# Late expert loop: the high half of the weighted activations is rounded on the Scalar engine, and the low half is interleaved with the accumulator additions on the Vector engine

A Trainium2 kernel in raw Bass, reviewed for correctness before it was run.

## The reference

~~~python
import math
import jax, jax.numpy as jnp
from jax import lax
import numpy as np
D_MODEL = 1024
BATCH = 1
SEQ = 512
DEPTH = 1
CHUNK = 64
D_MIX = D_MODEL
D_POOL = D_MIX // 2
D_LRU = D_MIX - D_POOL
POOL_WINDOWS = (2, 4, 8, 16)
POOL_GROUPS = len(POOL_WINDOWS)
POOL_GW = D_POOL // POOL_GROUPS
LRU_HEADS = 8
LRU_HD = D_LRU // LRU_HEADS
CONV_W = 4
LRU_C = 8.0
PEER_HEADS = 8
PEER_NKEYS = 128
PEER_N = PEER_NKEYS * PEER_NKEYS
PEER_DKEY = 256
PEER_TOPK = 16
PEER_BLOCK = 128
LN_EPS = 1e-5
ALPHA = (2.0 * DEPTH) ** 0.25
BETA = (8.0 * DEPTH) ** -0.25
kernel_name = "hybrid_pool_rglru_peer_deepnorm_adaln"
def layer_norm(x, g, b):
    xf = x.astype(jnp.float32)
    mu = jnp.mean(xf, axis=-1, keepdims=True)
    var = jnp.mean(jnp.square(xf - mu), axis=-1, keepdims=True)
    y = (xf - mu) * lax.rsqrt(var + LN_EPS)
    return (y * g.astype(jnp.float32) + b.astype(jnp.float32)).astype(x.dtype)
def pool_mixer(p, w_grp, scale):
    B, S, _ = p.shape
    pf = p.astype(jnp.float32).reshape(B, S, POOL_GROUPS, POOL_GW)
    cs = jnp.cumsum(pf, axis=1)
    count = jnp.arange(1, S + 1, dtype=jnp.float32)
    outs = []
    for g, w in enumerate(POOL_WINDOWS):
        cg = cs[:, :, g]
        lag = jnp.pad(cg[:, :S - w], ((0, 0), (w, 0), (0, 0)))
        mean = (cg - lag) / jnp.minimum(count, float(w))[None, :, None]
        outs.append(mean - pf[:, :, g])
    y = jnp.stack(outs, axis=2).astype(p.dtype)
    y = jnp.einsum('bsgi,gij->bsgj', y, w_grp).reshape(B, S, D_POOL)
    return y * scale
def _lin_rec_combine(left, right):
    a1, b1 = left
    a2, b2 = right
    return a1 * a2, a2 * b1 + b2
def rglru_mixer(xr, yg, conv_w, conv_b, wa, ba, wx, bx, lam):
    B, S, _ = xr.shape
    xc = lax.conv_general_dilated(xr, conv_w, window_strides=(1,), padding=((CONV_W - 1, 0),),
                                  dimension_numbers=('NWC', 'WIO', 'NWC'),
                                  feature_group_count=D_LRU) + conv_b
    xh = xc.reshape(B, S, LRU_HEADS, LRU_HD)
    r = jax.nn.sigmoid(jnp.einsum('bshi,hij->bshj', xh, wa) + ba).reshape(B, S, D_LRU)
    i = jax.nn.sigmoid(jnp.einsum('bshi,hij->bshj', xh, wx) + bx).reshape(B, S, D_LRU)
    log_a = -LRU_C * jax.nn.softplus(-lam.astype(jnp.float32)) * r.astype(jnp.float32)
    a = jnp.exp(log_a)
    b = jnp.sqrt(-jnp.expm1(2.0 * log_a)) * (i * xc).astype(jnp.float32)
    _, h = lax.associative_scan(_lin_rec_combine, (a, b), axis=1)
    return h.astype(xr.dtype) * jax.nn.gelu(yg)
def peer(h, w_q, k1, k2, u, v):
    B, S, D = h.shape
    T = B * S
    half = PEER_DKEY // 2
    hf = h.reshape(T, D)
    q = (hf @ w_q).reshape(T, PEER_HEADS, PEER_DKEY).astype(jnp.float32)
    q = (q - jnp.mean(q, -1, keepdims=True)) * lax.rsqrt(jnp.var(q, -1, keepdims=True) + LN_EPS)
    s1 = jnp.einsum('thd,nd->thn', q[..., :half], k1.astype(jnp.float32))
    s2 = jnp.einsum('thd,nd->thn', q[..., half:], k2.astype(jnp.float32))
    v1, i1 = lax.top_k(s1, PEER_TOPK)
    v2, i2 = lax.top_k(s2, PEER_TOPK)
    cand = (v1[..., :, None] + v2[..., None, :]).reshape(T, PEER_HEADS, PEER_TOPK * PEER_TOPK)
    vs, j = lax.top_k(cand, PEER_TOPK)
    e = (jnp.take_along_axis(i1, j // PEER_TOPK, axis=-1) * PEER_NKEYS
         + jnp.take_along_axis(i2, j % PEER_TOPK, axis=-1))
    g = jax.nn.softmax(vs, axis=-1).astype(h.dtype)
    nb = T // PEER_BLOCK
    hk = PEER_HEADS * PEER_TOPK
    xb_all = hf.reshape(nb, PEER_BLOCK, D)
    eb_all = e.reshape(nb, PEER_BLOCK, hk)
    gb_all = g.reshape(nb, PEER_BLOCK, hk)
    def block(args):
        xb, eb, gb = args
        act = jax.nn.gelu(jnp.einsum('td,tkd->tk', xb, u[eb]))
        return jnp.einsum('tk,tkd->td', gb * act, v[eb])
    out = lax.map(block, (xb_all, eb_all, gb_all))
    return out.reshape(B, S, D)
def setup_inputs(seed: int = 0) -> dict:
    key = jax.random.key(seed)
    ks = jax.random.split(key, 32)
    f32 = jnp.float32
    D = D_MODEL
    L = DEPTH
    def nrm(k, shape, s):
        return jax.random.normal(k, shape, f32) * s
    gate_slots = jnp.repeat(jnp.array([0.0, 0.0, 1.0, 0.0, 0.0, 1.0], f32), D)
    a_c = jax.random.uniform(ks[15], (L, D_LRU), f32, 0.9, 0.999)
    a0 = a_c ** (1.0 / LRU_C)
    return {
        "x": nrm(ks[0], (BATCH, SEQ, D), 1.0),
        "c": nrm(ks[1], (BATCH, D), 1.0),
        "ln0_g": 1.0 + nrm(ks[2], (D,), 0.02),
        "ln0_b": nrm(ks[3], (D,), 0.02),
        "ada_w": nrm(ks[4], (L, D, 6 * D), 0.2 * D ** -0.5),
        "ada_b": gate_slots + nrm(ks[5], (L, 6 * D), 0.02),
        "w_in": nrm(ks[6], (L, D, D_POOL + 2 * D_LRU), D ** -0.5),
        "pool_w": nrm(ks[7], (L, POOL_GROUPS, POOL_GW, POOL_GW), POOL_GW ** -0.5),
        "pool_scale": 1.0 + nrm(ks[8], (L, D_POOL), 0.02),
        "conv_w": nrm(ks[9], (L, CONV_W, 1, D_LRU), CONV_W ** -0.5),
        "conv_b": nrm(ks[10], (L, D_LRU), 0.02),
        "lru_wa": nrm(ks[11], (L, LRU_HEADS, LRU_HD, LRU_HD), LRU_HD ** -0.5),
        "lru_ba": nrm(ks[12], (L, LRU_HEADS, LRU_HD), 0.02),
        "lru_wx": nrm(ks[13], (L, LRU_HEADS, LRU_HD, LRU_HD), LRU_HD ** -0.5),
        "lru_bx": nrm(ks[14], (L, LRU_HEADS, LRU_HD), 0.02),
        "lru_lambda": jnp.log(a0) - jnp.log1p(-a0),
        "w_out": nrm(ks[16], (L, D_MIX, D), BETA * D_MIX ** -0.5),
        "ln1_g": 1.0 + nrm(ks[17], (L, D), 0.02),
        "ln1_b": nrm(ks[18], (L, D), 0.02),
        "peer_wq": nrm(ks[19], (L, D, PEER_HEADS * PEER_DKEY), D ** -0.5),
        "peer_k1": nrm(ks[20], (L, PEER_NKEYS, PEER_DKEY // 2), (PEER_DKEY // 2) ** -0.5),
        "peer_k2": nrm(ks[21], (L, PEER_NKEYS, PEER_DKEY // 2), (PEER_DKEY // 2) ** -0.5),
        "peer_u": nrm(ks[22], (L, PEER_N, D), D ** -0.5),
        "peer_v": nrm(ks[23], (L, PEER_N, D), BETA),
        "ln2_g": 1.0 + nrm(ks[24], (L, D), 0.02),
        "ln2_b": nrm(ks[25], (L, D), 0.02),
    }
def reference(x, c, ln0_g, ln0_b, ada_w, ada_b, w_in, pool_w, pool_scale, conv_w, conv_b,
              lru_wa, lru_ba, lru_wx, lru_bx, lru_lambda, w_out, ln1_g, ln1_b,
              peer_wq, peer_k1, peer_k2, peer_u, peer_v, ln2_g, ln2_b):
    x = layer_norm(x, ln0_g, ln0_b)
    cond = jax.nn.silu(c)
    for l in range(DEPTH):
        mod = cond @ ada_w[l] + ada_b[l]
        sh1, sc1, g1, sh2, sc2, g2 = [m[:, None, :] for m in jnp.split(mod, 6, axis=-1)]
        h = x * (1.0 + sc1) + sh1
        z = h @ w_in[l]
        zp = z[..., :D_POOL]
        zx = z[..., D_POOL:D_POOL + D_LRU]
        zg = z[..., D_POOL + D_LRU:]
        y_pool = pool_mixer(zp, pool_w[l], pool_scale[l])
        y_lru = rglru_mixer(zx, zg, conv_w[l], conv_b[l], lru_wa[l], lru_ba[l],
                            lru_wx[l], lru_bx[l], lru_lambda[l])
        y = jnp.concatenate([y_pool, y_lru], axis=-1) @ w_out[l]
        x = layer_norm(ALPHA * x + g1 * y, ln1_g[l], ln1_b[l])
        h = x * (1.0 + sc2) + sh2
        y = peer(h, peer_wq[l], peer_k1[l], peer_k2[l], peer_u[l], peer_v[l])
        x = layer_norm(ALPHA * x + g2 * y, ln2_g[l], ln2_b[l])
    return x
_drawn_inputs = setup_inputs
def setup_inputs(seed=0):
    import zlib
    import numpy as np
    out = dict(_drawn_inputs(seed))
    spreads = {}
    factors = {'lru_ba': 19.445, 'lru_bx': 5.725, 'ln2_g': 8.167, 'ln2_b': 8.021, 'pool_scale': 2.791}
    for name, (base, spread) in spreads.items():
        noise = np.random.default_rng([zlib.crc32(name.encode()), seed]).standard_normal(out[name].shape)
        drawn = base * np.exp(spread * noise) if base else spread * noise
        out[name] = __import__('jax').numpy.asarray(drawn.astype(out[name].dtype))
    for name, factor in factors.items():
        out[name] = (out[name] * factor).astype(out[name].dtype)
    return out
~~~

## The kernel before

This version passed the check below.

Parts that the change does not touch are left out, as marked.

~~~python
from contextlib import ExitStack
import concourse.bass as bass
from concourse import mybir
from concourse.alu_op_type import AluOpType as ALU
F32 = mybir.dt.float32
F32R = mybir.dt.float32r
F16 = mybir.dt.float16
U32 = mybir.dt.uint32
ACT = mybir.ActivationFunctionType
AX = mybir.AxisListType
P = 128
D = 1024
KD = D // P
S = 512
TB = S // P
NMOD = 6
WINDOWS = (2, 4, 8, 16)
NG = len(WINDOWS)
CONV_W = 4
H = 8
DK = 256
NK = 128
K = 16
PICKS = H * K
CHUNK_C = 512
PIECES = ([("ada", j) for j in range(4)] + [("win", 1), ("ada", 4), ("ada", 5), ("win", 0), ("ada", 6), ("ada", 7)]
          + [("win", 2), ("ada", 8), ("ada", 9), ("wout", 0), ("wout", 1), ("ada", 10)]
          + [("wq", 0), ("ada", 11), ("wq", 1), ("wq", 2), ("wq", 3)])
GATE_PIECES = (4, 5, 10, 11)
SLOTS = 4
SLOT_OF = [n % SLOTS for n in range(len(PIECES) - 5)] + [0, 3, 1, 2, 3]
CAND_A = 4 * K
CAND = CAND_A + (K - 4) * 4
LN_EPS = 1e-5
ALPHA = 2.0 ** 0.25
LRU_C = 8.0
DROPPED = -3.0e38
PAD_P = max(WINDOWS)
PAD_C = 4
NT = NK
GT = 2
RT = 2 * GT
OUTS = 2 * TB
NGROUP = NT // GT
LAST = NGROUP - GT
TOK = 2
PAIRS = 4
BATCH = PAIRS * TOK
BUFS = 4
STAGE_T = 64
NST = S // STAGE_T
T_TURN, T_RANK, T_SCATTER, T_STORE = 26, 28, 4 * TB, 20
T_EARLY = T_RANK + T_SCATTER + T_STORE
GATE_UP = 2.0 ** 15
COLS = {}
# ... lines 56 to 61 left out
NCOLS = _n
ROWS = ("ln0_g", "ln0_b", "ln1_g", "ln1_b", "ln2_g", "ln2_b", "gate1_b", "gate2_b")
FIN_POOL = 3
BANKS_X = (2, 3, 4, 5)
BANKS_H = (4, 5, 0, 1)
NZ = 12
Y_BANKS = 6
BANKS_RANK = (7, 1)
BANKS_SCATTER = (7, 6)
AT_SCORES = (6, 12)
AT_EXP = 24
C_ID, C_IOTA, C_ONE, C_MEAN, C_EPS, C_CNT = 0, P, 2 * P, 3 * P, 3 * P + 1, 3 * P + 2
NCONST = C_CNT + NG * PAD_P
class Chain:
    def __init__(self, eng, sem, reg=None, per=0):
        self.eng, self.sem, self.reg, self.per, self.n = eng, sem, reg, per, 0
    def link(self, ins):
        ins.then_inc(self.sem, 1)
        self.n += 1
        self.eng.wait_ge(self.sem, self.n if self.reg is None else self.reg * self.per + self.n)
def build(nc, x, cols, rows, consts, ada_w, w_in, w_out, wq, pool_w, wa, wx, k1t, k2t, ut, v, out):
    ctx = ExitStack()
    with ctx:
        def sb(name, shape, dt=F32):
            return ctx.enter_context(nc.sbuf_tensor(name, shape, dt))
        def sem(name):
            return ctx.enter_context(nc.semaphore(name))
        gates = nc.dram_tensor("gates_dram", [NT // 2, P, NST, 2 * STAGE_T], F32, kind="Internal").ap()
        early = nc.dram_tensor("early_dram", [T_EARLY, P, S], F32, kind="Internal").ap()
        bank = [ctx.enter_context(nc.psum_tensor(f"bank{i}", [P, 512], F32)) for i in range(8)]
# ... lines 92 to 109 left out
        ARENA = 23552
        wbuf = before.enter_context(nc.sbuf_tensor("wbuf", [P, SLOTS * KD * CHUNK_C], F32))
        arena = before.enter_context(nc.sbuf_tensor("arena", [P, ARENA], F32))
# ... lines 113 to 129 left out
        inv_count = cst[:, C_CNT:C_CNT + NG * PAD_P].rearrange("p (g w) -> p g w", g=NG)
        def vec(name, j=None):
            a, b = COLS[name]
            return col[:, a:b] if j is None else col[:, a + j:a + j + 1]
# ... lines 134 to 155 left out
        AFTER_Z = (8192 + 5120)
# ... lines 157 to 206 left out
        s_hhi, s_hlo, s_uhi, s_ulo, s_vhi, s_vlo, s_whi, s_wlo, s_keyof = (
            sem(n) for n in ("h_hi_ready", "h_lo_ready", "u_hi_ready", "u_lo_ready", "v_hi_ready", "v_lo_ready",
                             "weighted_hi_ready", "weighted_lo_ready", "key_table_ready"))
        s_amm, s_act, s_w, s_vmm, s_acc, s_zacc, s_fsd, s_frs, s_fnorm, s_fing = (
            sem(n) for n in ("expert_summed", "expert_gelu", "expert_weighted", "value_summed", "value_added",
                             "acc_zeroed", "final_sd_ready", "final_scale_ready", "final_normalised", "final_times_gain"))
# ... lines 213 to 247 left out
        def _(sp):
            for tb in range(TB):
                sp.dma_start(xt[:, tb, :], x[tb * P:(tb + 1) * P, :]).then_inc(s_x[tb], 16)
            for n, (name, j) in enumerate(PIECES):
                slot = SLOT_OF[n]
                if (name, j) in (("win", 0), ("wq", 3)):
                    sp.wait_ge(s_hlo, KD if name == "win" else 2 * KD)
                if slot in SLOT_OF[:n]:
                    sp.wait_ge(*used_up(max(m for m in range(n) if SLOT_OF[m] == slot)))
# ... lines 257 to 303 left out
            def load_group(i, r):
                g = i * RT + r
                if not isinstance(i, int) or T_EARLY + GT + 1 + g + RT < NT:
                    load_u(i, T_EARLY + GT + 1 + r)
                for j in range(GT):
                    s = (GT * (r + 1) + j) % RT
                    tile = i * (GT * RT) + (GT * (r + 1) + j)
                    if not isinstance(i, int) or tile + RT < NT:
                        sp.wait_ge(s_vlo, tile + 1)
                        sp.dma_start(v_raw[:, s:s + 1, :], v[bass.ds(tile + RT, 1)].rearrange("a p n -> p a n")
                                     ).then_inc(s_v[s], 16)
                s, pair = (r + 1) % RT, i * RT + (r + 1)
                if not isinstance(i, int) or pair + RT < NGROUP:
                    sp.wait_ge(s_w, i * (GT * RT) + (GT * (r + 1) + 1))
                    sp.dma_start(early_in[:, s:s + 1, :], early[bass.ds(pair + RT, 1)].rearrange("a p n -> p a n")
                                 ).then_inc(s_early[s], 16)
                if not isinstance(i, int) or pair + 2 < NGROUP:
                    sp.wait_ge(s_w, i * (GT * RT) + (GT * (r + 1) + 2))
                    sp.dma_start(gate_in[:, s % 2:s % 2 + 1].rearrange("p a b j t -> p a (b j t)"),
                                 gates[bass.ds(pair + 2, 1)].rearrange("a p b n -> p a (b n)")
                                 ).then_inc(s_g[s % 2], 16)
            for s in range(GT):
                sp.wait_ge(s_vlo, s + 1)
                sp.dma_start(v_raw[:, s, :], v[RT + s]).then_inc(s_v[s], 16)
            sp.wait_ge(s_w, 1)
            sp.dma_start(early_in[:, 0, :], early[RT]).then_inc(s_early[0], 16)
            sp.wait_ge(s_w, GT)
            sp.dma_start(gate_in[:, 0], gates[2].rearrange("p b (j t) -> p b j t", j=2)).then_inc(s_g[0], 16)
            for r in range(RT):
# ... lines 333 to 343 left out
        def _(pool):
# ... lines 345 to 359 left out
            def affine(nth, n):
# ... lines 361 to 364 left out
                if n < TB:
                    pool.tensor_tensor(xt[:, tb, :], xt[:, tb, :], row_g[:, :], ALU.mult).then_inc(s_x0mul, 1)
                else:
                    pool.wait_ge(s_x0mul, TB * nth + tb + 1)
                    pool.tensor_tensor(xt[:, tb, :], xt[:, tb, :], row_b[:, :], ALU.add).then_inc(s_x0, 1)
# ... lines 370 to 429 left out
            for n in range(T_EARLY - T_STORE - 1, T_EARLY):
# ... lines 431 to 433 left out
                split_u(0, GT + n)
            with pool.Fori(0, NT // RT - 1) as i:
                for c in range(GT, GT + RT):
                    split_v(c % RT, i * RT + c)
            for n in range(NT - GT, NT):
                split_v(n % RT, n)
            pool.wait_ge(s_rows, 96)
# ... lines 441 to 446 left out
        def _(act):
# ... lines 448 to 464 left out
            def hi_weights(n):
                if n < NZ:
                    wait_piece(act, "win", win_order[n // 4])
                    if n >= 2:
                        act.wait_ge(s_zmm, n - 1)
                else:
                    m = n - NZ
                    act.wait_ge(s_centre, m // 2 + 1)
                    if m >= 2:
                        act.wait_ge(s_qmm, m - 1)
                act.activation(u_hi[:, n % 2], weights(n), ACT.Copy).then_inc(s_wthi, 1)
            root_of_variance(0)
            hi_weights(0)
# ... lines 478 to 480 left out
            for n in range(12):
                dst = (zx[:, n % 4, PAD_C:], zp[:, n % 4, PAD_P:], zg[:, n % 4, :])[n // 4]
                act.wait_ge(s_zmm, n + 1)
                act.activation(dst, bank[n % 2][:, :], ACT.Copy).then_inc(s_zev, 1)
                if n + 2 < NZ:
                    hi_weights(n + 2)
# ... lines 487 to 493 left out
            for g in range(NG):
                act.wait_ge(s_poolmm, g + 1)
                act.activation(yT[:, g, :], bank[(6, 0)[g % 2]][:, :], ACT.Copy, scale=vec("pool_scale", g)
                               ).then_inc(s_poolev, 1)
            act.wait_ge(s_decay, 1)
# ... lines 499 to 507 left out
            root_of_variance(1)
            def queries(i, par, h, first):
                if not first:
                    act.wait_ge(s_smm, h - 1)
                for half in range(2):
                    act.wait_ge(s_qmm, h * 2 + (half + 1))
                    act.activation(qT[:, par, half, :], bank[half][:, :], ACT.Copy)
                    act.activation(sq[:, par, half, :], bank[half][:, :], ACT.Square).then_inc(s_qev, 1)
                    if h + 1 < H:
# ... lines 517 to 520 left out
            modulate(1, BANKS_H, scale2, bias2)
            def scores(par, h, first):
                act.wait_ge(s_smm, h + 1)
                if not first:
                    act.wait_ge(s_routed, h - 1)
                for b in range(2):
                    act.activation(s_all[:, par, 2 * b:2 * b + 2, :],
                                   bank[(2, 5)[par] + b][:, :].rearrange("p (t n) -> p t n", t=2), ACT.Copy
                                   ).then_inc(s_sev, 1)
            def hi_u(i, c):
                act.wait_ge(s_u[c % RT], i * 16 + 16 * (c // RT + 1))
                if c >= GT or not isinstance(i, int):
                    act.wait_ge(s_amm, i * RT + (c - (GT - 1)))
                act.activation(u_hi[:, c % GT], u_raw[:, c % RT], ACT.Copy).then_inc(s_uhi, 1)
            def early_gelu(i, c, banks):
                act.wait_ge(s_amm, i * RT + (c + 1))
                if c >= GT or not isinstance(i, int):
                    act.wait_ge(s_spill[c % GT], i * 32 + 16 * (c // GT))
                act.activation(gelu_out[:, c % GT, :], bank[banks[c % GT]][:, :], ACT.Gelu_apprx_tanh
# ... lines 540 to 547 left out
            for h in range(2, H):
                queries(0, h % 2, h, False)
                behind = 1 if h < H // 2 else 2
                if h not in (H // 2, H - 1):
                    scores((h - behind) % 2, h - behind, h - behind < 2)
            hi_u(0, 0)
# ... lines 554 to 564 left out
            for n, (dst, scale) in enumerate(((i1T, 1.0), (i2T, 1.0), (wT[:, 0:S // 2], GATE_UP),
                                              (wT[:, S // 2:], GATE_UP))):
                act.wait_ge(s_scmm, n + 1)
                src_at = slice(0, S) if n < 2 else slice((n - 2) * S // 2, (n - 1) * S // 2)
                made = bank[n][:, src_at]
                if n < 2:
                    made = made.rearrange("p (b t) -> p b t", t=BATCH)
                act.activation(dst, made, ACT.Copy, scale=scale).then_inc(s_scev, 1)
            for n in range(T_TURN, T_RANK):
                early_gelu(0, n, BANKS_SCATTER)
            with act.Fori(0, TB) as i:
                for s in range(RT):
                    b = s // 2
                    if s % 2 == 0:
                        act.wait_ge(s_stage[b], i * 16 + 16)
                    for q in range(8):
                        act.wait_ge(s_scmm, i * (P // 4) + (4 + s * 8 + q + 1))
                        at = (s % 2) * 32 + 4 * q
                        dst = stage[b][:, :, at:at + 4].rearrange("p i t -> p t i")
                        act.activation(dst, bank[q % 4][:, :].rearrange("p (t i) -> p t i", t=4), ACT.Copy,
                                       scale=1.0 / GATE_UP).then_inc(s_scev, 1)
                    early_gelu(i, T_RANK + s, BANKS_SCATTER)
            def hi_v(s, landed, free):
                act.wait_ge(s_v[s], landed)
                if free is not None:
                    act.wait_ge(s_vmm, free)
                act.activation(v_hi[:, s, :], v_raw[:, s, :], ACT.Copy).then_inc(s_vhi, 1)
            for n in range(T_STORE):
                early_gelu(0, T_RANK + T_SCATTER + n, BANKS_SCATTER)
                if n == T_STORE - 3:
                    act.wait_ge(s_stage[1], 16 * (TB + 1))
                    for j in range(GT):
                        hi_v(j, 16, None)
            def gelu(i, c, stored, used):
                act.wait_ge(s_amm, i * RT + (c + 1))
                if stored:
                    act.wait_ge(s_spill[c % GT], 16 * T_EARLY // GT)
                else:
                    act.wait_ge(s_w, used)
                act.activation(gelu_out[:, c % GT, :], bank[c % RT][:, :], ACT.Gelu_apprx_tanh).then_inc(s_act, 1)
            def group(i, r):
                g = i * RT + r
                for j in range(GT):
                    n = GT * (r + 1) + j
                    first = isinstance(i, int) and g == 0
                    hi_v(n % RT, i * (16 * GT) + 16 * (n // RT + 1), None if first else i * (RT * OUTS) + r * OUTS)
                gelu(i, T_EARLY + 1 + r, isinstance(i, int) and g == 0, i * (GT * RT) + GT * r)
                if not isinstance(i, int) or T_EARLY + GT + 1 + g < NT:
                    hi_u(i, T_EARLY + GT + 1 + r)
            gelu(0, T_EARLY, True, 0)
            hi_u(0, T_EARLY + GT)
            for r in range(RT):
                group(0, r)
            with act.Fori(1, NGROUP // RT - 2) as i:
                for r in range(RT):
                    group(i, r)
            for g in range(NGROUP - 2 * RT, LAST + 1):
                group(g // RT, g % RT)
            for tb in range(TB):
                act.wait_ge(s_ff, tb + 1)
                act.activation(sd[:, tb:tb + 1], mv[:, tb, 1:2], ACT.Sqrt, bias=eps).then_inc(s_fsd, 1)
                act.wait_ge(s_frs, tb + 1)
                act.activation(xt[:, tb, :], xt[:, tb, :], ACT.Identity, bias=nmean[:, tb:tb + 1],
                               scale=rstd[:, tb:tb + 1]).then_inc(s_fnorm, 1)
        @block.tensor
        def _(pe):
            def modulation(j):
                n = ada_order.index(j)
                pe.wait_ge(s_part, n + 1)
                if j in GATE_PIECES:
                    mm = pe.matmul(bank[(6, 3)[j % 2]][:, :], ones, part[:, n % 2, :], start=True, stop=True)
                else:
                    for m in range(4):
                        mm = pe.matmul(bank[7][:, 4 * j + m:4 * j + m + 1], part[:, n % 2, m * P:(m + 1) * P],
                                       ones[:, 0:1], start=True, stop=True)
                mm.then_inc(s_modmm, 1)
            def transposes(nth, banks, chunks=range(KD)):
                pe.wait_ge(s_ln, TB * (nth + 1))
                for k in chunks:
                    if k >= len(banks):
                        pe.wait_ge(s_h, KD * nth + k - len(banks) + 1)
                    for tb in range(TB):
                        mm = pe.transpose(bank[banks[k % len(banks)]][:, tb * P:(tb + 1) * P],
                                          xt[:, tb, k * P:(k + 1) * P], ident)
                    mm.then_inc(s_tr, 1)
            def thrice(out, k, n, pairs):
                (a_hi, a_lo), (b_hi, b_lo) = pairs
                pe.matmul(out, a_hi, b_hi, start=(k == 0), stop=False)
                pe.matmul(out, a_hi, b_lo, start=False, stop=False)
                return pe.matmul(out, a_lo, b_hi, start=False, stop=(k == n - 1))
            pe.wait_ge(s_cst, 16)
            transposes(0, BANKS_X, range(4))
            for j in range(4):
                modulation(j)
            transposes(0, BANKS_X, range(4, KD))
            for n in range(12):
                pe.wait_ge(s_wtlo, n + 1)
# ... lines 662 to 700 left out
            for n in range(2 * TB):
                if n >= Y_BANKS:
                    pe.wait_ge(s_yres, n - Y_BANKS + 1)
                mixer_output(n, range(NG if n < Y_BANKS else 0, KD)).then_inc(s_ymm, 1)
            transposes(1, BANKS_H)
            pe.wait_ge(s_yres, 2 * TB)
            modulation(10)
            modulation(11)
            def queries(par, h, first):
                for half in range(2):
                    pe.wait_ge(s_wtlo, NZ + 2 * h + half + 1)
                    if not first:
                        pe.wait_ge(s_qev, h * 2 + (half - 1))
                    for k in range(KD):
                        if first:
                            pe.wait_ge(s_hlo, KD + k + 1)
                        mm = thrice(bank[half][:, :], k, KD, ((u_hi[:, half, k, :], u_lo[:, half, k, :]),
                                                              (h_hi[:, k, :], h_lo[:, k, :])))
                    mm.then_inc(s_qmm, 1)
            def scores(par, h, first, var_at):
                pe.wait_ge(s_qev, h * 2 + 2)
                if not first:
                    pe.wait_ge(s_sev, h * 2 - 2)
                for tb in range(TB):
# ... lines 725 to 750 left out
            scores(0, H - 2, False, static_at(H - 2))
            def expert_inputs(i, c, b, free, chunks=range(KD)):
                if 0 in chunks:
                    pe.wait_ge(s_ulo, i * RT + (c + 1))
                    if free is not None:
                        pe.wait_ge(s_act, free)
                for k in chunks:
                    mm = thrice(bank[b][:, :], k, KD, ((u_hi[:, c % GT, k, :], u_lo[:, c % GT, k, :]),
# ... lines 759 to 762 left out
            for c in range(RT):
                if c == GT:
                    scores(1, H - 1, False, static_at(H - 1))
                expert_inputs(0, c, BANKS_RANK[c % GT], c - (GT - 1) if c >= GT else None)
            with pe.Fori(1, T_TURN // RT) as i:
                for c in range(RT):
# ... lines 769 to 801 left out
            for c in range(T_RANK + T_SCATTER, T_EARLY):
                expert_inputs(0, c, BANKS_SCATTER[c % GT], c - (GT - 1))
            def values(o, n, first, slots, j0=0, total=GT):
                t, d = slice(o // 2 * P, (o // 2 + 1) * P), slice(o % 2 * 512, (o % 2 + 1) * 512)
                if not first:
                    pe.wait_ge(s_acc, n - 3)
                for j, s in enumerate(slots, j0):
                    mm = thrice(bank[4 + o % 4][:, :], j, total, ((w_hi[:, s, t], w_lo[:, s, t]),
                                                                       (v_hi[:, s, d], v_lo[:, s, d])))
                if j == total - 1:
                    mm.then_inc(s_vmm, 1)
            def group(i, r):
                c = T_EARLY + 1 + r
                expert_inputs(i, c, c % RT, i * RT + (c - (RT - 1)))
                pe.wait_ge(s_wlo, i * (GT * RT) + GT * (r + 1))
                pe.wait_ge(s_vlo, i * (GT * RT) + GT * (r + 1))
                for o in range(OUTS):
                    first = isinstance(i, int) and i == 0 and r == 0 and o < 4
                    values(o, i * (RT * OUTS) + (r * OUTS + o), first, range(r * GT % RT, r * GT % RT + GT))
            pe.wait_ge(s_scev, 4 + S // 4)
            expert_inputs(0, T_EARLY, T_EARLY % RT, T_EARLY - (RT - 1))
# ... lines 823 to 828 left out
            for g in range(NGROUP - 2 * RT, LAST):
                group(g // RT, g % RT)
            c = NT - 1
            expert_inputs(0, c, c % RT, c - (RT - 1))
            last = LAST * OUTS
            pe.wait_ge(s_wlo, NT - GT)
            pe.wait_ge(s_vlo, NT - GT)
            for o in range(OUTS // 2):
                values(o, last + o, False, range(GT), 0, RT)
            pe.wait_ge(s_wlo, NT)
            pe.wait_ge(s_vlo, NT)
            for o in range(OUTS // 2):
                values(o, last + o, True, range(GT, RT), GT, RT)
            for o in range(OUTS // 2, OUTS):
                values(o, last + o, False, range(RT), 0, RT)
        @block.vector
        def _(ve):
# ... lines 846 to 858 left out
            def partial_modulation(j):
# ... lines 860 to 863 left out
                for k in range(KD):
                    if k == 0:
                        link(ve.tensor_scalar(part[:, n % 2, :], piece("ada", j)[:, k, :], silu_c[:, k:k + 1],
                                              None, ALU.mult))
                        continue
                    last = ve.scalar_tensor_tensor(out=part[:, n % 2, :], in0=piece("ada", j)[:, k, :],
# ... lines 870 to 890 left out
            def low_input(nth, banks, scale, bias):
                ve.wait_ge(s_part, len(ada_order) if nth else 4)
                ve.wait_ge(s_sc, nth + 1)
                for k in range(KD):
# ... lines 895 to 918 left out
            ve.wait_ge(s_expl, 1)
            link(ve.tensor_scalar(z, e, 2.0, None, ALU.add))
            link(ve.reciprocal(r, z))
            link(ve.tensor_tensor(z, e, r, ALU.mult))
            link(ve.tensor_tensor(z2, z, z, ALU.mult))
            link(ve.tensor_scalar(p, z2, 1.0 / 19, None, ALU.mult))
            for n in range(17, 1, -2):
                link(ve.scalar_tensor_tensor(out=p, in0=p, scalar=1.0 / n, in1=z2, op0=ALU.add, op1=ALU.mult))
            link(ve.scalar_tensor_tensor(out=p, in0=p, scalar=1.0, in1=z, op0=ALU.add, op1=ALU.mult))
            link(ve.scalar_tensor_tensor(out=p, in0=p, scalar=2.0, in1=m, op0=ALU.mult, op1=ALU.add))
            ve.tensor_scalar(decay, p, -LRU_C, None, ALU.mult)
            ve.tensor_scalar(ndecay, p, LRU_C, None, ALU.mult).then_inc(s_decay, 1)
            ve.wait_ge(s_zero, 6)
            for t in range(CONV_W):
                for c in range(4):
                    w = vec("conv_w", 4 * t + c)
                    shifted = zx[:, c, PAD_C - CONV_W + 1 + t:PAD_C - CONV_W + 1 + t + S]
                    if t == 0:
                        ve.wait_ge(s_zev, c + 1)
                        last = ve.tensor_scalar(xc[:, c, :], shifted, w, vec("conv_b", c), ALU.mult, ALU.add)
                    else:
                        last = ve.scalar_tensor_tensor(out=xc[:, c, :], in0=shifted, scalar=w, in1=xc[:, c, :],
                                                       op0=ALU.mult, op1=ALU.add)
# ... lines 942 to 995 left out
            def scaled_means(i):
                ve.tensor_scalar(hmean[:, bass.ds(i * 2, 1), :], hsum[:, bass.ds(i * 2, 1), :],
                                 -1.0 / DK, None, ALU.mult).then_inc(s_hmean, 1)
                ve.tensor_scalar(hmean[:, bass.ds(i * 2 + 1, 1), :], hsum[:, bass.ds(i * 2 + 1, 1), :],
                                 -1.0 / DK, None, ALU.mult).then_inc(s_hmean, 1)
            ve.wait_ge(s_rowg, 2)
            ve.wait_ge(s_x0, TB)
            ve.wait_ge(s_lru, 4)
            partial_modulation(10)
            for tb in range(TB):
# ... lines 1006 to 1017 left out
                if tb:
                    normalise(1, tb - 1)
                else:
                    partial_modulation(11)
                    wait_piece(ve, "wq", 0)
                    link(head_means(0))
                    scaled_means(0)
            normalise(1, TB - 1)
            def top_k(parts, step, done=None):
                for val, idx, data in parts:
                    last = ve.max(val[:, 0:8], data)
# ... lines 1029 to 1044 left out
            def route(par, h, chain):
# ... lines 1046 to 1063 left out
                ve.tensor_copy(vs[:, :, bass.ds(h * K, K)], c_val)
                ve.tensor_scalar(dci[0], ci, 2, None, ALU.logical_shift_right)
                ve.tensor_scalar(dci[1], ci, 4, None, ALU.logical_shift_right)
                ve.tensor_scalar(dci[2], ci, 12, None, ALU.bitwise_and)
                step(ve.tensor_scalar(dci[3], ci, 3, None, ALU.bitwise_and))
                ve.scalar_tensor_tensor(out=ka, in0=dci[0], scalar=-12.0, in1=dci[1], op0=ALU.add, op1=ALU.max)
                step(ve.scalar_tensor_tensor(out=low, in0=ci, scalar=float(CAND_A), in1=dci[2],
# ... lines 1071 to 1095 left out
            w4 = wt.rearrange("p t (h k) -> p t h k", h=H)
            full = [P, TB, H, K]
            link(ve.tensor_tensor(v4, v4, pk[:, 1, :].rearrange("p (h t) -> p t h", h=H).unsqueeze(3).to_broadcast(full),
                                  ALU.mult))
            ve.tensor_tensor(w4, v4, v4[:, :, :, 0:1].to_broadcast(full), ALU.subtract).then_inc(s_shift, 1)
            ve.tensor_copy(key_of, iota.unsqueeze(2).to_broadcast([P, P, TOK]))
            ve.wait_ge(s_exp, 1)
            link(ve.tensor_reduce(pk[:, 2, :].rearrange("p (t h) -> p t h", t=TB), v4, AX.X, ALU.add))
            link(ve.reciprocal(pk[:, 3, :], pk[:, 2, :]))
            ve.tensor_tensor(w4, v4, pk[:, 3, :].rearrange("p (t h) -> p t h", t=TB).unsqueeze(3).to_broadcast(full),
                             ALU.mult).then_inc(s_wt, 1)
            ve.wait_ge(s_scev, 4)
            for b in range(2):
                ve.sem_inc(s_stage[b], 16)
            wT_b = wT.rearrange("p (b t) -> p b t", t=BATCH)
            ve.tensor_copy(wTh, wT_b).then_inc(s_keyof, 1)
            ve.wait_ge(s_keyof, 1)
            ve.tensor_tensor(wTl, wT_b, wTh, ALU.subtract).then_inc(s_keyof, 1)
            ve.wait_ge(s_keyof, 2)
            both = [P, 2, PAIRS, P, TOK]
            def split_u(i, c):
                ve.wait_ge(s_uhi, i * RT + (c + 1))
                ve.tensor_tensor(u_lo[:, c % GT], u_raw[:, c % RT], u_hi[:, c % GT].bitcast(F32), ALU.subtract
                                 ).then_inc(s_ulo, 1)
            def index_onehots(i, m):
                if m >= BUFS or not isinstance(i, int):
                    ve.wait_ge(s_scmm, i * (P // 4) + (4 + 2 * (m - BUFS + 1)))
                ve.tensor_tensor(onehot[m % BUFS], key_of.unsqueeze(1).unsqueeze(1).to_broadcast(both),
                                 of_batch(iT, i * (P // BATCH) + m), ALU.is_equal).then_inc(s_onehot, 1)
            def gate_onehots(i, m):
                ve.wait_ge(s_onehot, i * (P // BATCH) + (m + 1))
                ve.tensor_tensor(gate[m % BUFS], onehot[m % BUFS][:, 0:1].to_broadcast(both),
                                 of_batch(wThl, i * (P // BATCH) + m), ALU.mult).then_inc(s_hot, 1)
            def batches(i):
                for m in range(0, P // BATCH, 2):
                    index_onehots(i, m)
                    index_onehots(i, m + 1)
                    gate_onehots(i, m)
                    gate_onehots(i, m + 1)
                    if m % BUFS == BUFS - 2:
                        split_u(i, T_RANK + GT - 1 + m // BUFS)
            ve.wait_ge(s_ulo, T_RANK + 1)
            batches(0)
            with ve.Fori(1, TB) as i:
                batches(i)
            def weigh(i, c, free):
                s, j, n = c % RT, c % GT, i * (GT * RT) + c
                if j == 0:
                    ve.wait_ge(s_early[c // GT % RT], i * 16 + 16 * (c // (GT * RT) + 1))
                else:
                    ve.wait_ge(s_act, i * RT + (T_EARLY + c // GT + 1))
                g = c // GT
                ve.wait_ge(s_g[g % 2], i * 32 + 16 * (g // 2 + 1))
                made = (early_in[:, g % RT, :] if j == 0 else gelu_out[:, g % GT, :])
                ve.tensor_tensor(w_full[:, j, :].rearrange("p (b t) -> p b t", b=NST),
                                 made.rearrange("p (b t) -> p b t", b=NST), gate_in[:, g % 2, :, j, :], ALU.mult
                                 ).then_inc(s_w, 1)
                if free is not None:
                    ve.wait_ge(s_vmm, free)
                ve.wait_ge(s_w, n + 1)
                ve.tensor_copy(w_hi[:, s, :], w_full[:, j, :]).then_inc(s_whi, 1)
                ve.wait_ge(s_whi, n + 1)
                ve.tensor_tensor(w_lo[:, s, :], w_full[:, j, :], w_hi[:, s, :].bitcast(F32), ALU.subtract
                                 ).then_inc(s_wlo, 1)
            def add_up(o, n):
                ve.wait_ge(s_vmm, n + 1)
                part = acc[:, o // 2, (o % 2) * 512:(o % 2 + 1) * 512]
                ve.tensor_tensor(part, part, bank[4 + o % 4][:, :], ALU.add).then_inc(s_acc, 1)
            def group(i, r):
                g = i * RT + r
                first = isinstance(i, int) and g == 0
                for j in range(GT):
                    weigh(i, GT * (r + 1) + j, None if first else i * (RT * OUTS) + r * OUTS)
                if not isinstance(i, int) or T_EARLY + GT + 1 + g < NT:
                    split_u(i, T_EARLY + GT + 1 + r)
                if not first:
                    ve.wait_ge(s_acc, i * (RT * OUTS) + r * OUTS)
                for o in range(OUTS):
                    add_up(o, i * (RT * OUTS) + (r * OUTS + o))
            ve.wait_ge(s_scmm, 4 + S // 4)
            weigh(0, 0, None)
            weigh(0, 1, None)
            ve.wait_ge(s_zacc, 1)
            ve.wait_ge(s_ulo, T_EARLY + GT)
            split_u(0, T_EARLY + GT)
            for r in range(RT):
                group(0, r)
            with ve.Fori(1, NGROUP // RT - 2) as i:
                for r in range(RT):
                    group(i, r)
            for g in range(NGROUP - 2 * RT, LAST):
                group(g // RT, g % RT)
            last_sum = LAST * OUTS
            ve.wait_ge(s_acc, last_sum)
            ve.wait_ge(s_rowg, 4)
            ve.wait_ge(s_x0, 2 * TB)
            ve.wait_ge(s_rows, 96)
            link = Chain(ve, s_cf).link
            for tb in range(TB):
                last = ve.tensor_tensor(acc[:, tb, :], acc[:, tb, :], row_gate[:, :], ALU.mult)
            link(last)
            for tb in range(TB):
                last = ve.scalar_tensor_tensor(out=xt[:, tb, :], in0=xt[:, tb, :], scalar=ALPHA, in1=acc[:, tb, :],
                                               op0=ALU.mult, op1=ALU.add)
            link(last)
            for n in range(NT - GT, NT):
                weigh(0, n, last_sum)
            ve.wait_ge(s_wlo, NT)
            def scale_and_bias(tb):
                ve.wait_ge(s_fsd, tb + 1)
                link(ve.reciprocal(rstd[:, tb:tb + 1], sd[:, tb:tb + 1]))
                ve.scalar_tensor_tensor(out=nmean[:, tb:tb + 1], in0=mv[:, tb, 0:1], scalar=-1.0,
                                        in1=rstd[:, tb:tb + 1], op0=ALU.mult, op1=ALU.mult).then_inc(s_frs, 1)
            for tb in range(TB):
                for half in range(2):
                    o = 2 * tb + half
                    ve.wait_ge(s_vmm, last_sum + o + 1)
                    ve.tensor_tensor(w_full[:, half, :], bank[4 + o % 4][:, :], row_gate[:, half * 512:(half + 1) * 512],
                                     ALU.mult).then_inc(s_acc, 1)
                    piece_x = xt[:, tb, half * 512:(half + 1) * 512]
                    ve.wait_ge(s_acc, last_sum + o + 1)
                    link(ve.tensor_tensor(piece_x, piece_x, w_full[:, half, :], ALU.add))
                    last = ve.bn_stats(st[:, tb, half, :], piece_x)
                link(last)
                ve.bn_aggr(mv[:, tb, :], st[:, tb, :, :]).then_inc(s_ff, 1)
                if tb:
                    scale_and_bias(tb - 1)
            scale_and_bias(TB - 1)
            for tb in range(FIN_POOL, TB):
                ve.wait_ge(s_fnorm, tb + 1)
                link(ve.tensor_tensor(xt[:, tb, :], xt[:, tb, :], row_g[:, :], ALU.mult))
                ve.tensor_tensor(xt[:, tb, :], xt[:, tb, :], row_b[:, :], ALU.add).then_inc(s_fin[tb], 1)
STEPS_ROUTE = 13
def constants():
    import numpy as np
    a = np.zeros((P, NCONST), np.float32)
    a[:, C_ID:C_ID + P] = np.eye(P)
    a[:, C_IOTA:C_IOTA + P] = np.arange(P)
    a[:, C_ONE:C_ONE + P] = 1.0
    a[:, C_MEAN] = 1.0 / DK
    a[:, C_EPS] = LN_EPS
    for g, w in enumerate(WINDOWS):
        for t in range(PAD_P):
            a[:, C_CNT + g * PAD_P + t] = 1.0 / min(t + 1, w)
    return a
def kernel(x, c, ln0_g, ln0_b, ada_w, ada_b, w_in, pool_w, pool_scale, conv_w, conv_b,
           lru_wa, lru_ba, lru_wx, lru_bx, lru_lambda, w_out, ln1_g, ln1_b,
           peer_wq, peer_k1, peer_k2, peer_u, peer_v, ln2_g, ln2_b):
    import numpy as np
    import concourse.bacc as bacc
    from concourse.bass_utils import run_bass_kernel_spmd
    def chunks(a):
# ... lines 1248 to 1255 left out
    arrays = {
# ... lines 1257 to 1259 left out
        "k1t": np.asarray(peer_k1)[0].T, "k2t": np.asarray(peer_k2)[0].T,
        "ut": np.asarray(peer_u)[0].reshape(NGROUP, GT, P, KD, P).transpose(1, 0, 4, 3, 2).reshape(NT, P, KD, P),
        "v": np.asarray(peer_v)[0].reshape(NT, P, D),
    }
    arrays = {n: np.ascontiguousarray(a) for n, a in arrays.items()}
    nc = bacc.Bacc("TRN2", target_bir_lowering=False, num_devices=1)
    ins = {n: nc.dram_tensor(n + "_dram", a.shape, F32, kind="ExternalInput").ap() for n, a in arrays.items()}
    out = nc.dram_tensor("out_dram", (S, D), F32, kind="ExternalOutput").ap()
# ... lines 1268 to 1272 left out
~~~

## The change

In the late loop the Vector engine multiplies each tile by its gate, splits the product into a rounded high part and a remainder, and adds the value matmuls into `acc`. The change moves the rounding copy into `w_hi` to the Scalar engine as `high_weights`, next to its other rounding copies. The old `weigh` becomes `weigh` (the product) and `low_weights` (the remainder). The remainder is placed after the second of eight accumulator additions, so that the Vector engine works while the Scalar engine rounds.

~~~diff
--- before.py
+++ after.py
@@ -607,13 +607,23 @@
                 for j in range(GT):
                     n = GT * (r + 1) + j
                     first = isinstance(i, int) and g == 0
                     hi_v(n % RT, i * (16 * GT) + 16 * (n // RT + 1), None if first else i * (RT * OUTS) + r * OUTS)
+                free = None if isinstance(i, int) and g == 0 else i * (RT * OUTS) + r * OUTS
+                high_weights(i, GT * (r + 1), free)
                 gelu(i, T_EARLY + 1 + r, isinstance(i, int) and g == 0, i * (GT * RT) + GT * r)
                 if not isinstance(i, int) or T_EARLY + GT + 1 + g < NT:
                     hi_u(i, T_EARLY + GT + 1 + r)
+                high_weights(i, GT * (r + 1) + 1, free)
+            def high_weights(i, c, free):
+                if free is not None:
+                    act.wait_ge(s_vmm, free)
+                act.wait_ge(s_w, i * (GT * RT) + (c + 1))
+                act.activation(w_hi[:, c % RT, :], w_full[:, c % GT, :], ACT.Copy).then_inc(s_whi, 1)
             gelu(0, T_EARLY, True, 0)
             hi_u(0, T_EARLY + GT)
+            for n in range(GT):
+                high_weights(0, n, None)
             for r in range(RT):
                 group(0, r)
             with act.Fori(1, NGROUP // RT - 2) as i:
                 for r in range(RT):
@@ -1137,10 +1147,10 @@
             ve.wait_ge(s_ulo, T_RANK + 1)
             batches(0)
             with ve.Fori(1, TB) as i:
                 batches(i)
-            def weigh(i, c, free):
-                s, j, n = c % RT, c % GT, i * (GT * RT) + c
+            def weigh(i, c):
+                j = c % GT
                 if j == 0:
                     ve.wait_ge(s_early[c // GT % RT], i * 16 + 16 * (c // (GT * RT) + 1))
                 else:
                     ve.wait_ge(s_act, i * RT + (T_EARLY + c // GT + 1))
@@ -1149,12 +1159,12 @@
                 made = (early_in[:, g % RT, :] if j == 0 else gelu_out[:, g % GT, :])
                 ve.tensor_tensor(w_full[:, j, :].rearrange("p (b t) -> p b t", b=NST),
                                  made.rearrange("p (b t) -> p b t", b=NST), gate_in[:, g % 2, :, j, :], ALU.mult
                                  ).then_inc(s_w, 1)
+            def low_weights(i, c, free):
+                s, j, n = c % RT, c % GT, i * (GT * RT) + c
                 if free is not None:
                     ve.wait_ge(s_vmm, free)
-                ve.wait_ge(s_w, n + 1)
-                ve.tensor_copy(w_hi[:, s, :], w_full[:, j, :]).then_inc(s_whi, 1)
                 ve.wait_ge(s_whi, n + 1)
                 ve.tensor_tensor(w_lo[:, s, :], w_full[:, j, :], w_hi[:, s, :].bitcast(F32), ALU.subtract
                                  ).then_inc(s_wlo, 1)
             def add_up(o, n):
@@ -1164,18 +1174,23 @@
             def group(i, r):
                 g = i * RT + r
                 first = isinstance(i, int) and g == 0
                 for j in range(GT):
-                    weigh(i, GT * (r + 1) + j, None if first else i * (RT * OUTS) + r * OUTS)
+                    weigh(i, GT * (r + 1) + j)
                 if not isinstance(i, int) or T_EARLY + GT + 1 + g < NT:
                     split_u(i, T_EARLY + GT + 1 + r)
                 if not first:
                     ve.wait_ge(s_acc, i * (RT * OUTS) + r * OUTS)
                 for o in range(OUTS):
+                    if o == OUTS // 4:
+                        for j in range(GT):
+                            low_weights(i, GT * (r + 1) + j, None if first else i * (RT * OUTS) + r * OUTS)
                     add_up(o, i * (RT * OUTS) + (r * OUTS + o))
             ve.wait_ge(s_scmm, 4 + S // 4)
-            weigh(0, 0, None)
-            weigh(0, 1, None)
+            for n in range(GT):
+                weigh(0, n)
+            for n in range(GT):
+                low_weights(0, n, None)
             ve.wait_ge(s_zacc, 1)
             ve.wait_ge(s_ulo, T_EARLY + GT)
             split_u(0, T_EARLY + GT)
             for r in range(RT):
@@ -1198,9 +1213,11 @@
                 last = ve.scalar_tensor_tensor(out=xt[:, tb, :], in0=xt[:, tb, :], scalar=ALPHA, in1=acc[:, tb, :],
                                                op0=ALU.mult, op1=ALU.add)
             link(last)
             for n in range(NT - GT, NT):
-                weigh(0, n, last_sum)
+                weigh(0, n)
+            for n in range(NT - GT, NT):
+                low_weights(0, n, last_sum)
             ve.wait_ge(s_wlo, NT)
             def scale_and_bias(tb):
                 ve.wait_ge(s_fsd, tb + 1)
                 link(ve.reciprocal(rstd[:, tb:tb + 1], sd[:, tb:tb + 1]))
~~~

## The check

The check is the build for the chip, then a run in the instruction-level simulator with its race detector on. The run must end, and the outputs must be finite and agree with the reference within bounds. The ways it can end:

A. it passes
B. a data race: two accesses to the same memory (SBUF, PSUM or DRAM) that nothing orders, a PSUM bank conflict among them
C. a semaphore race: a wait that different increments can meet, or an increment or clear that is not ordered with a wait and can change what the wait sees
D. deadlock or hang: instructions wait on each other for ever, whether the build finds the cycle, the simulator stops, or the run times out
E. NaN or inf turns up in an output or on the way
F. wrong values: finite, but they differ from the reference by more than the check allows
G. a read of memory that was never written or still holds another tile's data, or an access out of bounds
H. the build refuses the kernel: no space, an operand or instruction that the hardware rules do not allow, or a check of the builder such as low-precision accumulation
I. the chip stops the program with an error

## The review, before the run

Notation: `RT`=4, `GT`=2, `OUTS`=8, `NGROUP`=64, `LAST`=62, `T_EARLY`=64. Group g = 4i+r handles the weights of pair g+1, tiles 2g+2 and 2g+3.

**Counts on `s_whi`.** Only the Scalar engine increments it now. The two calls before the loop give tiles 0 and 1. Groups 0..3, `Fori(1, 14)` and 56..62 give tiles 2..127, which makes 128 in tile order. `low_weights` waits for `n + 1` with n = 8i+c. The Vector groups stop at 61 (tile 125), and the tail handles 126 and 127. The counts match.

**`w_full` (two slots).** Vector writes it. Scalar reads it after `act.wait_ge(s_w, i * (GT * RT) + (c + 1))`. Tile n+2 overwrites the slot only after Vector has passed `ve.wait_ge(s_whi, n + 1)` in `low_weights(n)`, earlier in its stream. The dropped `s_w` wait before the subtraction is implied through `s_whi`. The final phase reuses `w_full` as scratch after `s_wlo >= NT`, so both last Scalar reads are over.

**`w_hi` (four slots).** Tile n replaces tile n-4, from pair g-1. PE finishes that pair at `s_vmm` = 8g, and `free` = 32i+8r = 8g. The earlier Vector read of the slot precedes `s_wlo`, hence those matmuls. For the last pair, `free` = 15·32+16 = 496 = `last_sum`. Groups without a wait touch slots 0..3 for the first time. PE waits only on `s_wlo`, but Scalar write, `s_whi`, Vector, `s_wlo`, PE is a chain. `v_hi` already uses that shape through Pool.

**`w_lo`.** It has the same `free` as before. The write now falls amid group g's additions, while PE reads the other pair of slots.

**First write and old contents.** Scalar's first write to `w_hi` follows `s_w >= 1`, so it follows everything Vector had waited for, `s_scmm` included. The old copy stood at the same point.

**Deadlock, steady state (least trust).** Scalar now waits for Vector before its gelu:
- Scalar's even rounding needs `s_w >= 2g+3`, the first multiply of Vector group g. That multiply needs only loaded `early_in` and `gate_in`.
- Vector's odd multiply needs `s_act >= T_EARLY+g+2`, the gelu in Scalar group g. That gelu needs the even rounding and `s_amm >= T_EARLY+g+2`.
- PE supplies this `s_amm` at the start of its group g, before any wait on pair g+1.
- `split_u` needs `hi_u`, which comes before the odd rounding. The odd rounding needs only the odd multiply.
- Additions 0 and 1 need `s_wlo >= 2g+2`, raised in Vector group g-1. `low_weights` then meets an `s_whi` that Scalar can already raise. PE outputs 6 and 7 wait for `s_acc` from additions 2 and 3, which follow.

No cycle.

**Deadlock, start.** Multiply 1 needs gelu 64, which precedes `hi_u(0, T_EARLY + GT)` and both roundings. `s_w` therefore reaches 2 without them. `split_u` of tile 66 finds its `hi_u` already issued.

**Deadlock, tail.** Scalar group 62 issues `hi_v` for 126 and 127 before it waits for `s_w >= 127`, so Pool can finish `split_v` and go on to the rows. Vector's `s_rows`, `s_rowg` and `s_x0` waits come before multiply 126. The visible SP gate wait ends at `s_w >= 124`. PE's expert tile 127 needs `s_act >= 124`, not the last weights.

**Other semaphores.** `high_weights` raises neither `s_act` nor `s_uhi`, so those counts stand.

**Banks.** No PSUM operand moved. Gelu uses banks 0..3 and the value sums use 4..7, guarded by unchanged `s_act` and `s_acc` waits.

**Types and numerics.** `ACT.Copy` from F32 into a rounded buffer is what `v_hi` and `u_hi` already use. The remainder is computed from the actual `w_hi`, so the split compensates itself. As the Trainium skill's ScalarE page says, copy is in every table set.

**Python.** `high_weights` is defined after `group` but before its first call. Every old caller of `weigh` with three arguments was changed.

The remaining doubt is an SP or Pool wait in the omitted lines that would close a loop through Scalar's new stall.

Chances: A 91%, B 3%, C 1%, D 3%, E 0.3%, F 0.7%, G 0.3%, H 0.5%, I 0.2%.

Forecast: A.

## The result

The version failed with a data race.

~~~text
RaceCondition: Single-core race (core 0)
WRITE(w_full) without proper synchronization with prior op READ(w_full) which is DVE instruction #1055, but this WRITE is only synchronized with DVE instructions through #1054.
Prior Instruction I-7378 : DVE TensorTensor wait:S[weighted_hi_ready]>=1 out=[dt.float32r@w_lo_set:[[2048, 128], [1, 512]]] in=[dt.float32@w_full_set:[[1024, 128], [1, 512]], dt.float32@w_hi_set:[[2048, 128], [1, 512]]] op=AluOpType.subtract  update:S[weighted_lo_ready]++1
Current Instruction I-7387 : DVE TensorTensor wait:S[gate_pair_landed1]>=16 out=[dt.float32@w_full_set:[[1024, 128], [1, 512]]] in=[dt.float32@early_in_set+512:[[2048, 128], [1, 512]], dt.float32@gate_in_set+1024:[[2048, 128], [128, 8], [1, 64]]] op=AluOpType.mult  update:S[expert_weighted]++1
Prior Instruction Traceback:
  File
~~~

## The repair

A later version passed the same check. Against the failing version:

~~~diff
--- before.py
+++ after.py
@@ -1144,18 +1144,20 @@
                     gate_onehots(i, m + 1)
                     if m % BUFS == BUFS - 2:
                         split_u(i, T_RANK + GT - 1 + m // BUFS)
             ve.wait_ge(s_ulo, T_RANK + 1)
             batches(0)
             with ve.Fori(1, TB) as i:
                 batches(i)
             def weigh(i, c):
                 j = c % GT
+                if c >= GT:
+                    ve.wait_ge(s_wlo, i * (GT * RT) + (c - GT + 1))
                 if j == 0:
                     ve.wait_ge(s_early[c // GT % RT], i * 16 + 16 * (c // (GT * RT) + 1))
                 else:
                     ve.wait_ge(s_act, i * RT + (T_EARLY + c // GT + 1))
                 g = c // GT
                 ve.wait_ge(s_g[g % 2], i * 32 + 16 * (g // 2 + 1))
                 made = (early_in[:, g % RT, :] if j == 0 else gelu_out[:, g % GT, :])
                 ve.tensor_tensor(w_full[:, j, :].rearrange("p (b t) -> p b t", b=NST),
                                  made.rearrange("p (b t) -> p b t", b=NST), gate_in[:, g % 2, :, j, :], ALU.mult
~~~

## Why

**The pair.** The printed operands name both tiles. The prior read is the subtraction in `low_weights(0, 0)`: it waits for `weighted_hi_ready` at 1, and `w_lo`, `w_full` and `w_hi` all start at offset 0. The current write is the multiply in `weigh(0, 2)`. For c = 2, g = 1 and j = 0, so it waits for `s_g[1]` at 16. It reads `early_in` at +512 and `gate_in` at +1024, and writes `w_full` slot 0. It overwrites the product of tile 0, which the subtraction reads.

**Why nothing orders them.** In Vector's code the order is `weigh(0, 0)`, `weigh(0, 1)`, `low_weights(0, 0)`, `low_weights(0, 1)`, `split_u(0, T_EARLY + GT)`, then `weigh(0, 2)`. Only the increment of `s_wlo` says that the first subtraction is complete, or an increment by a later Vector instruction. No wait before `weigh(0, 2)` depends on either.

- `ve.wait_ge(s_whi, n + 1)` in `low_weights(0, 1)` waits for Scalar's rounding of tile 1, which had waited for `s_w` >= 2. That proves Vector complete through `weigh(0, 1)`, the instruction just before the first subtraction. This fits "through #1054" against #1055.
- The `s_uhi` wait in `split_u` is met by `hi_u(0, T_EARLY + GT)`, which Scalar issues before either rounding.
- `s_early` and `s_g` are met by DMA loads. The tool shows that the `s_zacc` and `s_ulo` waits add nothing.

**What had ordered them before.** The old `weigh` waited, on Vector, for Vector's own `s_w` and for `s_whi` raised by its own `tensor_copy`. The Vector instructions of tile 1 that raised them stood after the subtraction of tile 0 in the stream, so passing both waits of tile 1 proved it complete. The change dropped the first wait, gave `s_whi` to Scalar, and put both multiplies ahead of both subtractions. Those two old waits had served the next tile's reuse of `w_full` as well as the read of its own operands.

**How far it reaches.** By counting, this start is the only bare place (not run separately).

- `weigh(0, 3)` waits for `s_act` >= 66. Scalar's gelu for that follows its rounding of tile 2, which waited for `s_w` >= 3, raised after both subtractions.
- In group g the subtractions stand before addition 2. PE's output 6 waits for `s_acc` >= 8g+3, so for addition 2. Addition 6 then waits for that output. So Vector learns through PE that the subtractions are complete before it starts group g+1.
- Before tile 126 Vector waits for `s_acc` at `last_sum`, which covers the subtractions of tiles 124 and 125.

**The repair.** It adds `if c >= GT:` and `ve.wait_ge(s_wlo, i * (GT * RT) + (c - GT + 1))` to `weigh`. For tile 2 this is `s_wlo` >= 1, the completion of the subtraction that last read the slot. For any tile n it is the subtraction of tile n-2. Tiles 0 and 1 are excluded, having no predecessor there. The increments come from earlier instructions of the same stream, so the wait cannot close a cycle. It is a real wait for completion, hence a cure and not a silencing. Both lines belong to it and nothing else was changed; the repaired version passed.

**Not settled.** The tool stopped at one pair. That the later groups would have passed without the wait rests on the count. A single wait for `s_wlo` >= 1 before `weigh(0, 2)` may have been enough (not run).

## On a chip

No harm on a chip is shown. The Trainium skill's VectorE page measures stale data when a Vector instruction reads, with no semaphore between, what the one before it wrote; this is the opposite case, a later write over an earlier read, with two other Vector instructions between, in a queue the page on TensorE calls strict FIFO. Damage looks unlikely on that ground, but nothing shown rules it out.

## The review in hindsight

The review looked at the right buffer and closed it with a line that covers only one of its two readers: "Tile n+2 overwrites the slot only after Vector has passed `ve.wait_ge(s_whi, n + 1)` in `low_weights(n)`, earlier in its stream." That wait stands before the subtraction, so passing it proves that Scalar's read of `w_full` is over. It does not prove that the subtraction, itself a reader of `w_full`, has finished. For the reuse of the slot the review names Scalar as the reader and not the subtraction.

"The dropped `s_w` wait before the subtraction is implied through `s_whi`" holds for the operand. It left unasked what else that wait had ordered: tile 1's waits had covered tile 0's subtraction.

The printed code has places where program order is not relied on. Vector waits on its own `s_keyof` between dependent instructions, on its own `s_acc` before adding again, and through `link` elsewhere. Listing both readers of `w_full` and asking which increment reports each would have led to `s_wlo`, which no wait on Vector before `weigh(0, 2)` names. By the count above the steady-state groups hold, through `s_acc` and PE, so the entry before the loop had to be traced by itself.

## What to carry to other kernels

When one step of a same-engine chain moves to another engine, list every reader of each reused buffer and find, for each, the increment that reports its completion and a wait on it before the next write. A wait in front of a reader does not prove that this reader has finished, and in this race check an earlier place in the Vector engine's queue does not count as completion. Before dropping a wait an engine makes on its own semaphore, work out which earlier instructions it also covered. Trace the entry before the loop separately: a chain through other engines that protects every later trip may not yet exist there.
